# A change to a kernel

A Trainium2 kernel in raw Bass. Each change is traced through the code before it is run; then its result is given, and at the end why.

## The inputs

From the reference program:

~~~python
D_MODEL = 1024
BATCH = 1
SEQ = 1024
DEPTH = 1
CHUNK = 64
Q_BLOCK = 128
RET_HEADS = 4
RET_DK = 128
RET_DV = 256
RET_QK = RET_HEADS * RET_DK
RET_V = RET_HEADS * RET_DV
FOX_HEADS = 8
FOX_DH = 128
FOX_W = FOX_HEADS * FOX_DH
D_FF = (((8 * D_MODEL + 2) // 3 + 255) // 256) * 256
ROPE_THETA = 10000.0
EPS = 1e-6
SPLIT = (RET_QK, RET_QK, RET_V, RET_V, FOX_W, FOX_W, FOX_W, FOX_HEADS, D_MODEL, D_MODEL)
D_IN = 2 * RET_QK + 2 * RET_V + 3 * FOX_W + FOX_HEADS + 2 * D_MODEL
kernel_name = "hybrid_retention_fox_gated_block"
_drawn_inputs = setup_inputs
def setup_inputs(seed: int = 0) -> dict:
    key = jax.random.key(seed)
    ks = jax.random.split(key, 16)
    f32 = jnp.float32
    L, D = DEPTH, D_MODEL
    nrm = lambda k, shape, fan: jax.random.normal(k, shape, f32) * (fan ** -0.5)
    return {
        "x": jax.random.normal(ks[0], (BATCH, SEQ, D), f32),
        "c": jax.random.normal(ks[1], (BATCH, D), f32),
        "ada_w": nrm(ks[2], (L, D, 6 * D), D) * 0.5,
        "ada_b": 0.01 * jax.random.normal(ks[3], (L, 6 * D), f32),
        "norm1_w": 1.0 + 0.01 * jax.random.normal(ks[4], (L, D), f32),
        "w_in": nrm(ks[5], (L, D, D_IN), D),
        "b_f": 1.0 + 3.0 * jax.random.uniform(ks[6], (L, FOX_HEADS), f32),
        "ret_proj": nrm(ks[7], (L, RET_V, D), RET_V),
        "fox_proj": nrm(ks[8], (L, FOX_W, D), FOX_W),
        "w_out": nrm(ks[9], (L, D, D), D),
        "norm2_w": 1.0 + 0.01 * jax.random.normal(ks[10], (L, D), f32),
        "w_gate": nrm(ks[11], (L, D, D_FF), D),
        "w_up": nrm(ks[12], (L, D, D_FF), D),
        "w_down": nrm(ks[13], (L, D_FF, D), D_FF),
        "norm_f_w": 1.0 + 0.01 * jax.random.normal(ks[14], (D,), f32),
    }
def setup_inputs(seed=0):
    import zlib
    import numpy as np
    out = dict(_drawn_inputs(seed))
    spreads = {}
    factors = {'ada_b': 5.68, 'norm1_w': 8.0, 'norm2_w': 8.0, 'norm_f_w': 5.761}
    for name, (base, spread) in spreads.items():
        noise = np.random.default_rng([zlib.crc32(name.encode()), seed]).standard_normal(out[name].shape)
        drawn = base * np.exp(spread * noise) if base else spread * noise
        out[name] = __import__('jax').numpy.asarray(drawn.astype(out[name].dtype))
    for name, factor in factors.items():
        out[name] = (out[name] * factor).astype(out[name].dtype)
    return out
~~~

## The kernel

This version passes the check below. Parts that the changes do not touch are left out, as marked.

~~~python
import concourse.bass as bass
from concourse import mybir
from contextlib import ExitStack
import numpy as np
F32 = mybir.dt.float32
F32R = mybir.dt.float32r
ALU = mybir.AluOpType
ACT = mybir.ActivationFunctionType
P = 128
D = 1024
S = 1024
KT = D // P
TT = S // P
HALF = 512
RH, DK, DV, CHUNK = 4, 128, 256, 64
FH, DH = 8, 128
# ... lines 17 to 22 left out
RET_TILES = 8
T_RET = 0
T_FF = T_RET + RET_TILES * RH
T_FOX = T_FF + 3
FOX_TILES = 4
T_WO = T_FOX + FOX_TILES * (FH - 1) + 2
SLOTS = 4
PAIR_TILES = 6
# ... lines 31 to 33 left out
CHUNKS = [(0, 3), (3, 4), (7, 4)]
RC = P + 4
def host_constants():
    half = DK // 2
# ... lines 38 to 57 left out
def hybrid_block(nc, x, c, ada_w, ada_b, norm1_w, w_in, b_f, ret_proj, fox_proj, w_out, norm2_w,
# ... lines 59 to 76 left out
    with ctx:
        def sb(name, shape, dt=F32, stack=ctx):
            return stack.enter_context(nc.sbuf_tensor("b_" + name, shape, dt))
        def sem(name):
            return ctx.enter_context(nc.semaphore(name))
        def f(ap):
            return ap.bitcast(F32)
        ps = ctx.enter_context(nc.psum_tensor("ps", [P, 8, HALF], F32))
# ... lines 85 to 92 left out
        spare = sb("spare", [P, 1])
        cvec = sb("cvec", [P, KT])
        cact = sb("cact", [P, KT])
        bf = sb("bf", [FH, 1])
# ... lines 97 to 100 left out
        def carve(kb):
            st = ExitStack()
            sb(f"pad{next(pads)}", [P, kb * 256], F32, st)
            return st
        st = ExitStack()
# ... lines 106 to 108 left out
        st.close()
        act_q = [None] * Q7
        for q, kb in enumerate((64, 80, 168, 184, 200, 136, 152)):
            st = carve(kb)
            act_q[q] = sb(f"act_q{q}", [P, 2, KT // 2, HALF], F32R, st)
            st.close()
        st = carve(96)
        quad_t = sb("quad_t", [P, 4, HALF], F32, st)
        st.close()
# ... lines 118 to 123 stand in the diff
        st = carve(96)
        fb = sb("fb", [P, 3, 2, HALF], F32, st)
        snap = sb("snap", [P, 3, HALF], F32, st)
        cb = sb("cb", [P, 3, HALF], F32, st)
        fsum = sb("fsum", [P, 2, HALF], F32, st)
        fu = sb("fu", [P, 3, 2, HALF], F32R, st)
        st.close()
        st = carve(96)
        kept = sb("kept", [P, 20, HALF], F32R, st)
        st.close()
        da, db = [None] * 3, [None] * 3
        for n, (ka, kb) in enumerate(((64, 80), (168, 184), (200, 136))):
            st = carve(ka)
            da[n] = sb(f"da{n}", [P, 4, 2, HALF], F32R, st)
            st.close()
            st = carve(kb)
            db[n] = sb(f"db{n}", [P, 2, 4, HALF], F32R, st)
            st.close()
        dr = [None] * 4
        for n, kb in enumerate((40, 48, 56, 32)):
            st = carve(kb)
            dr[n] = sb(f"dr{n}", [P, 4, HALF], F32, st)
            st.close()
        st = carve(152)
# ... lines 148 to 150 left out
        st = carve(108)
        dn3 = sb("dn3", [P, 4, HALF], F32, st)
        st.close()
        st = ExitStack()
        res2 = sb("res2", [P, TT, D], F32, st)
        st.close()
        st = carve(64)
# ... lines 158 to 160 left out
        hT = sb("hT", [P, 2, KT, S], F32R)
        w_split = sb("w_split", [P, SLOTS, 2, 1024], F32R)
# ... lines 163 to 169 left out
        st = ExitStack()
# ... lines 171 to 175 left out
        st = ExitStack()
# ... lines 177 to 185 left out
        gT = sb("gT", [P, 2, S], F32, st)
        rope = sb("rope", [P, 2, S], F32, st)
        rc = sb("rc", [P, RC], F32, st)
        rss = sb("rss", [P, 4, TT], F32, st)
        st.close()
        vT = vt_ro[:, :].rearrange("p (e s) -> p e s", e=2)
        ro = vt_ro[:, :].rearrange("p (b e) -> p b e", e=DV)
        st = ExitStack()
        fq2 = sb("fq2", [P, 2, S], F32R, st)
        fk2 = sb("fk2", [P, 2, S], F32R, st)
        fv2 = sb("fv2", [P, 2, TT, DH], F32R, st)
        fvT = sb("fvT", [P, S], F32, st)
        probs = sb("probs", [P, TT * (TT + 1) // 2 * P], F32, st)
        pT2 = sb("pT2", [P, 3, 2, HALF], F32R, st)
        fy2 = sb("fy2", [P, 2, S], F32R, st)
        negf = sb("negf", [P, S], F32, st)
        smax = sb("smax", [P, 5, TT], F32, st)
        wd = sb("wd", [P, 2, D], F32, st)
        wd_sum = sb("wd_sum", [P, HALF], F32, st)
# ... lines 205 to 214 stand in the diff
        f2 = sb("f2", [P, 2, 2, S], F32R, st)
        ga = sb("ga", [P, 2, HALF], F32, st)
        gb = sb("gb", [P, 2, HALF], F32, st)
        fin = sb("fin", [P, 2, HALF], F32, st)
        mret = sb("mret", [P, 2, S], F32, st)
        grow = sb("grow", [P, D], F32, st)
        st.close()
# ... lines 222 to 224 left out
        w_hi = [sem(f"w_hi{i}") for i in range(SLOTS)]
        w_ready = [sem(f"w_ready{i}") for i in range(SLOTS)]
        w_used = [sem(f"w_used{i}") for i in range(SLOTS)]
# ... lines 228 to 245 left out
        n_tr, n_hi, n_lo = (sem(f"n_{k}") for k in ("tr", "hi", "lo"))
# ... lines 247 to 250 left out
        r_job, r_sw, r_m, r_chain, r_rot, r_hi, r_qk = (
            sem(f"r_{k}") for k in ("job", "sw", "m", "chain", "rot", "hi", "qk"))
        r_v, r_g, r_sc, r_st, r_sthi, r_stlo = (sem(f"r_{k}") for k in ("v", "g", "sc", "st", "sthi", "stlo"))
        r_tr, r_trhi, r_trlo = (sem(f"r_{k}") for k in ("tr", "trhi", "trlo"))
        r_inc, r_state, r_stahi, r_stalo = (sem(f"r_{k}") for k in ("inc", "state", "stahi", "stalo"))
        r_out, r_ro, r_ss, r_ms, r_rt, r_rg, r_ron = (
            sem(f"r_{k}") for k in ("out", "ro", "ss", "ms", "rt", "rg", "ron"))
# ... lines 258 to 263 stand in the diff
            sem(f"a_{k}") for k in ("job", "qkhi", "qk", "v", "tr", "vhi", "vlo"))
        a_nf, a_s, a_t, a_neg, a_e, a_r, a_p = (sem(f"a_{k}") for k in ("nf", "s", "t", "neg", "e", "r", "p"))
        a_pt, a_pthi, a_ptlo, a_pv, a_yhi, a_ylo, a_pj, a_acc = (
            sem(f"a_{k}") for k in ("pt", "pthi", "ptlo", "pv", "yhi", "ylo", "pj", "acc"))
        pair_sems = {k: {n: sem(f"{k}_{n}") for n in (
            "job", "ga", "gm", "gb", "gbm", "f", "hi", "lo", "pj", "acc", "grow")} for k in "o"}
# ... lines 270 to 284 left out
        AFTER_QK = 4 * RH
        h_sum, h_hi, h_lo, x_sum = r_sc, r_st, r_sthi, r_stlo
        AFTER_ST = 2 * RH
# ... lines 288 to 329 left out
        def loaded(c):
            m0, n_m = CHUNKS[c]
# ... lines 332 to 338 left out
        PAIRS = FT // 2
# ... lines 340 to 362 left out
        def down_raw(eng, g):
# ... lines 364 to 374 left out
            m0, n_m = CHUNKS[c]
            eng.dma_start(dr[g % 4][:, 0:n_m], down_units_d[l, m0:m0 + n_m].rearrange("m p c -> p m c")).then_inc(d_raw[g % 4], 16)
        def down_units(eng, c, l):
# ... lines 378 to 382 left out
            m0, n_m = loaded(c)
# ... lines 384 to 400 left out
        def _(sp):
# ... lines 402 to 426 left out
            def load(src, base, j, it=0, per=0, cols=True):
                n = base + j
                slot, turn = slot_turn(base, j - 2, it, per)
                if not isinstance(turn, int) or n >= 2:
                    sp.wait_ge(w_ready[slot], turn + 1)
                dst = w_stage[:, n % 2, :]
                if cols:
                    dst = dst.rearrange("p (k c) -> p k c", c=P)
# ... lines 435 to 468 left out
            def wd_load(m):
                src = wdown[ds(m * 2 * P, 2 * P), :].rearrange("(e p) d -> p e d", p=P)
# ... lines 471 to 473 left out
            def wd_store(m):
                def store(l, made, src):
                    dst = down_rows[ds((m + l * PAIRS) * P, P), :]
# ... lines 477 to 529 left out
            slot, turn = slot_turn(T_WO, 4 + PAIR_TILES * (KT // 2 - 2) + 3)
# ... lines 531 to 578 left out
        def _(pool):
            pool.memset(ada_acc[:, :], 0.0).then_inc(s_azero, 1)
            def split(base, j, it=0, per=0, scaled=False):
                slot, turn = slot_turn(base, j, it, per)
                n = base + j
                src = w_stage[:, n % 2, :]
                hi, lo = w_split[:, slot, 0, :], w_split[:, slot, 1, :]
                pool.wait_ge(w_loaded[n % 2], 16 * (it * (per // 2) + n // 2) + 16)
                if scaled:
                    pool.tensor_tensor(src, src, grow[:, :], ALU.mult).then_inc(w_g, 1)
                return slot, turn, src, hi, lo
            def finish(base, j, part):
                slot, turn, src, hi, lo = part
                if may_follow(turn):
                    pool.wait_ge(w_used[slot], turn)
                pool.tensor_tensor(spare[0:1, :], src[0:1, 0:1], src[0:1, 0:1], ALU.add)
                pool.tensor_scalar(hi, src, 1.0, None, ALU.mult).then_inc(w_hi[slot], 1)
                pool.wait_ge(w_hi[slot], turn + 1)
                pool.tensor_tensor(lo, src, f(hi), ALU.subtract).then_inc(w_ready[slot], 1)
            def tile(base, j, it=0, per=0):
                finish(base, j, split(base, j, it, per))
            def scaled_tile(base, j, count, it=0, per=0):
                part = split(base, j, it, per, scaled=True)
                pool.wait_ge(w_g, count)
# ... lines 603 to 606 left out
            for ch in range(2):
                pool.memset(ada_acc2[:, ch, :], 0.0).then_inc(s_azero, 1)
            for j in range(4, RET_TILES):
                tile(T_RET, j)
# ... lines 611 to 617 stand in the diff
                pool.memset(macc[:, k, :], 0.0).then_inc(s_mzero, 1)
            pool.wait_ge(s_grow2, 16)
            def wd_make(m):
                made = 6 * m
                b11, b12, b21, b22 = wd_block(0, 0), wd_block(0, 1), wd_block(1, 0), wd_block(1, 1)
                pool.wait_ge(wd_in, 16 * m + 16)
                pool.tensor_tensor(wd[:, 0, :], wd[:, 0, :], grow2[:, :], ALU.mult).then_inc(wd_made, 1)
                pool.wait_ge(wd_made, made + 1)
                pool.tensor_tensor(wd_sum[:, :], b12, b11, ALU.subtract).then_inc(wd_made, 1)
                pool.tensor_tensor(wd[:, 1, :], wd[:, 1, :], grow2[:, :], ALU.mult).then_inc(wd_made, 1)
                pool.wait_ge(wd_made, made + 3)
                pool.tensor_tensor(b12, b22, b12, ALU.subtract).then_inc(wd_made, 1)
                pool.wait_ge(wd_out[0], 32 * m + 32)
                pool.tensor_tensor(b11, b22, wd_sum[:, :], ALU.subtract).then_inc(wd_made, 1)
                pool.wait_ge(wd_made, made + 5)
                pool.tensor_tensor(b21, b21, b11, ALU.subtract).then_inc(wd_made, 1)
            with pool.Fori(0, WD_TWICE) as h:
# ... lines 635 to 640 left out
            with pool.Fori(WD_TWICE, FH - 1) as h:
# ... lines 642 to 648 left out
            def pair_splits(base, pairs, sems, scaled_before):
# ... lines 650 to 667 left out
                for half in range(2):
                    pool.wait_ge(sems["ga"], n + half + 1)
                    pool.tensor_tensor(ga[:, half, :], ga[:, half, :], mret[:, 1, half * HALF:(half + 1) * HALF],
                                       ALU.mult).then_inc(sems["gm"], 1)
                part = split(end, 1, scaled=True)
                pool.wait_ge(sems["f"], n)
                for half in range(2):
                    pool.wait_ge(sems["gb"], n + half + 1)
                    pool.tensor_tensor(gb[:, half, :], gb[:, half, :], macc[:, KT - 1, half * HALF:(half + 1) * HALF],
                                       ALU.mult).then_inc(sems["gbm"], 1)
                    pool.wait_ge(sems["gbm"], n + half + 1)
                    pool.wait_ge(sems["gm"], n + half + 1)
                    pool.wait_ge(sems["lo"], n + half - 1)
                    pool.tensor_tensor(fin[:, half, :], ga[:, half, :], gb[:, half, :], ALU.add).then_inc(sems["f"], 1)
# ... lines 682 to 723 left out
        def _(pe):
            def mm(o, l, r, start, stop):
                return pe.matmul(o, l, r, start=start, stop=stop)
# ... lines 727 to 732 left out
            def blk(t):
                return slice(t * P, (t + 1) * P)
            def job_part(bank, place, half, m0, m1):
                for m in range(m0, m1):
                    k, which = m // 3, m % 3
                    w = w_split[:, place[0], int(which == 2), blk(k)]
                    a = hT[:, int(which == 1), k, half * HALF:(half + 1) * HALF]
                    last = mm(ps[:, bank, :], w, a, m == 0, m == 23)
                return last
            def job_end(last, half, place, s):
                last.then_inc(s if half == 0 else w_used[place[0]], 1)
            def job(bank, place, half, s):
                if half == 0:
                    pe.wait_ge(w_ready[place[0]], place[1] + 1)
                job_end(job_part(bank, place, half, 0, 24), half, place, s)
# ... lines 748 to 757 left out
            def first_jobs(places):
                for place in places:
                    pe.wait_ge(w_ready[place[0]], place[1] + 1)
                for half in range(2):
# ... lines 762 to 767 left out
                    for j in range(2):
                        job_end(last[j], half, places[j], r_job)
            pe.wait_ge(s_const, 80)
            pe.wait_ge(s_identr, 3)
            def vectors(n):
                pe.wait_ge(s_aused, (n + 1) * KT)
                for b in range(KT):
                    at = ada_cols(n * KT).start + b * P
                    last = mm(ps[:, n, b:b + 1], ada_acc[:, at:at + P], ones[:, :], True, True)
# ... lines 777 to 781 left out
            def later_vectors():
# ... lines 783 to 786 left out
                for b in range(KT, 3 * KT):
                    mm(ps[:, 0, b:b + 1], ada_acc2[:, b // 16, blk(b % 16)], ones[:, :], True, True)
                for r, at in enumerate((0, D)):
                    for q in range(2):
                        last = mm(ps[0:1, 4 + 2 * r + q, :], ones[:, :],
                                  ada_acc2[:, r, at + q * HALF:at + (q + 1) * HALF], True, True)
                last.then_inc(s_mod, 1)
# ... lines 794 to 800 stand in the diff
                    u = 2 * j + half
                    if u < 2:
                        pe.wait_ge(r_g, h * 4)
                    elif u < 6:
                        pe.wait_ge(r_m, h * 4 + (2 * u - 7 if first else u - 1))
# ... lines 806 to 809 left out
                    job(u % 2, place[j], half, r_job)
                if first:
                    pe.wait_ge(s_modT, 2)
                    first_jobs(place[0:2])
                else:
                    rest_begun(place[0], r_job)
                    ret_job(0, 1)
                for j in (1, 2):
                    if not (first and j == 1):
# ... lines 819 to 837 left out
                for n in range(4):
                    e, q = n // 2, n % 2
                    if n == 0:
                        pe.wait_ge(w_ready[place[4][0]], place[4][1] + 1)
# ... lines 842 to 878 left out
                pe.wait_ge(w_ready[place[5][0]], place[5][1] + 1)
                pe.wait_ge(r_g, h * 4 + 1)
                job_part(0, place[5], 0, 0, 16)
# ... lines 882 to 884 left out
                job_end(job_part(0, place[5], 0, 16, 24), 0, place[5], r_job)
# ... lines 886 to 888 left out
                job_part(1, place[5], 1, 0, 18)
                for u in range(4):
# ... lines 891 to 895 left out
                    for b in range(4):
                        last = pe.transpose(ps[:, 2 + e, blk(b)], ro[:, 4 * q + b, blk(e)], ident)
                    last.then_inc(r_rtr, 1)
                    if u == 1:
                        job_end(job_part(1, place[5], 1, 18, 24), 1, place[5], None)
                if first:
                    later_vectors()
                pe.wait_ge(w_ready[following[0]], following[1] + 1)
# ... lines 904 to 910 stand in the diff
                    q, k = u // KT, u % KT
                    if k == 0:
                        pe.wait_ge(r_ylo, h * 4 + 2 * q + 2)
                    if first and u == 0:
# ... lines 915 to 917 left out
                    for e in range(2):
                        slot = place[6 + e][0]
                        last = product(ps[:, 4 + u % 4, :], pair(w_split[:, slot], blk(k)),
                                       pair(kst[:, e], slice(q * HALF, (q + 1) * HALF)), e == 0, e == 1)
                        if u == 15:
                            last.then_inc(w_used[slot], 1)
# ... lines 924 to 935 stand in the diff
                        pe.wait_ge(g_z, half + 1)
                    else:
                        pe.wait_ge(a_qk, half + 1)
                    job(half, place[j], half, a_job)
            pe.wait_ge(r_ym, 4 * RH)
            pe.wait_ge(r_acc, 16 * RH)
            steps = [(0, s) for s in range(4)] + [(1, s) for s in range(8)]
            def fox_head(base, h, more):
# ... lines 944 to 947 left out
                def v_transposes(q):
                    pe.wait_ge(a_v, h * 2 + q + 1)
                    for b in range(4):
                        last = pe.transpose(ps[:, 6 + q, blk(b)], fvT[:, blk(4 * q + b)], ident)
                    last.then_inc(a_tr, 1)
                p_wo = slot_turn(T_WO, 0)
                def next_part(m0, m1):
                    if not more:
                        for m in range(m0, m1):
                            half, at = m // 24, m % 24
                            if at == 0 and half == 0:
                                pe.wait_ge(w_ready[p_wo[0]], p_wo[1] + 1)
                            if at == 0:
                                pe.wait_ge(a_v, h * 2 + half + 1)
                            last = job_part(half, p_wo, half, at, at + 1)
                            if at == 23:
                                job_end(last, half, p_wo, pair_sems["o"]["job"])
                        return
                    for m in range(m0, m1):
                        j, half, at = m // 48, m // 24 % 2, m % 24
                        if at == 0:
                            if half == 0:
                                pe.wait_ge(w_ready[p_next[j][0]], p_next[j][1] + 1)
# ... lines 971 to 978 left out
                pe.wait_ge(w_ready[p_v[0]], p_v[1] + 1)
# ... lines 980 to 998 left out
                def p_transposes(n):
# ... lines 1000 to 1004 left out
                    for t in range(max(4 * g, s), 4 * g + 4):
                        at = (t * (t + 1) // 2 + s) * P
# ... lines 1007 to 1023 left out
                slot, turn = p_out
# ... lines 1025 to 1039 left out
            def pair_stage(base, pairs, s, bread):
                def first(e, which, i, place):
# ... lines 1042 to 1046 left out
                def second(i, places):
                    def part(u, e):
                        t, q = u // 2, u % 2
                        slot = places[e][0]
# ... lines 1051 to 1185 left out
        def _(act):
            def half_of(buf, half):
                return buf[:, half * HALF:(half + 1) * HALF]
# ... lines 1189 to 1193 left out
            def norm_rows(n, rows, xn, ready=None, scale=True, skip=()):
                for t in range(TT + 2):
# ... lines 1196 to 1203 left out
                    if t >= 2 and scale and t - 2 not in skip:
                        act.wait_ge(n_r, n * TT + t - 1)
                        act.activation(xn[:, t - 2, :], rows[:, t - 2, :], ACT.Copy,
                                       scale=stat[:, 3, t - 2:t - 1]).then_inc(n_xn, 1)
            def norm_hi():
                act.wait_ge(s_amul, 1)
                act.wait_ge(s_modT, 2)
                for u in range(1, 16, 2):
                    k = norm_unit(u)[1]
                    act.wait_ge(n_tr, u + 1)
                    act.activation(turned(u), ps[:, 4 + u % 4, :].rearrange("p (b c) -> p b c", c=P), ACT.Identity,
                                   scale=amul[:, k:k + 1], bias=modT[:, k:k + 1]).then_inc(n_tmp[1], 1)
# ... lines 1216 to 1230 left out
            def ret_head(h, first):
# ... lines 1232 to 1246 left out
                def out_copy(b):
                    act.wait_ge(r_out, h * 8 + b + 1)
                    act.activation(ro[:, b, :], ps[:, 6 + b % 2, 0:DV], ACT.Copy).then_inc(r_ro, 1)
# ... lines 1250 to 1253 left out
                for i, u in enumerate(turn_order(first)):
# ... lines 1255 to 1259 left out
                    act.activation(rsw[P // 2:P, :], ps[0:P // 2, bank, :], ACT.Copy).then_inc(r_sw, 1)
                    act.wait_ge(r_rot, h * 4 + i + 1)
                    dst = rq2[:, 0, :] if j == 0 else kst[:, 0, 0, :]
                    act.activation(half_of(dst, half), rm[:, i % 2, :], ACT.Copy).then_inc(r_hi, 1)
                v_copy(2)
                for q in range(2):
                    act.wait_ge(r_st, h * 2 + q + 1)
                    act.activation(half_of(kst[:, 1, 0], q), rm[:, q, :], ACT.Copy).then_inc(r_sthi, 1)
                v_copy(3)
                for q in range(2):
                    act.wait_ge(r_tr, h * 6 + q + 1)
                    act.activation(kd2[:, 0, 4 * q:4 * q + 4, :],
                                   ps[:, 2 + q, :].rearrange("p (b d) -> p b d", d=P), ACT.Copy,
                                   scale=rc[:, P:P + 1]).then_inc(r_trhi, 1)
                for n in range(4):
                    e, q = n // 2, n % 2
                    act.wait_ge(r_tr, h * 6 + n + 3)
                    act.activation(rv2[:, 0, 4 * q:4 * q + 4, e * P:(e + 1) * P],
                                   ps[:, 2 + q, :].rearrange("p (b d) -> p b d", d=P), ACT.Copy).then_inc(r_trhi, 1)
# ... lines 1279 to 1298 left out
                for u in range(4):
# ... lines 1300 to 1303 left out
                    act.activation(half_of(kst[:, e, 0], q), rm[:, u % 2, :], ACT.Copy).then_inc(r_yhi, 1)
                if first:
# ... lines 1306 to 1309 left out
            ret_head(0, True)
            with act.Fori(0, RH - 1) as i:
                ret_head(i + 1, False)
            act.wait_ge(r_const, 32 + 16 * RH)
            act.wait_ge(r_acc, 16 * RH)
            act.dma_start(ret_merge, macc[:, :, :].rearrange("p k s -> p (k s)")).then_inc(r_spill, 16)
# ... lines 1316 to 1329 stand in the diff
                act.activation(half_of((fq2, fk2)[j][:, 0], half), ps[:, half, :], ACT.Copy,
                               scale=DH ** -0.5 if j == 0 else 1.0).then_inc(a_qkhi, 1)
            for n in range(4):
                qk_hi(n, 0, 1, place[1:])
            act.wait_ge(g_scan, SCANNED)
# ... lines 1335 to 1337 left out
            def fox_head(base, h, more):
# ... lines 1339 to 1341 left out
                def v_copy(half):
                    unit_wait(a_job, h * 3 + 3, half, p_v)
                    act.activation(half_of(fvT, half), ps[:, half, :], ACT.Copy).then_inc(a_v, 1)
                def v_hi(q):
                    act.wait_ge(a_tr, h * 2 + q + 1)
                    act.activation(fv2[:, 0, 4 * q:4 * q + 4, :],
                                   ps[:, 6 + q, :].rearrange("p (b d) -> p b d", d=P), ACT.Copy).then_inc(a_vhi, 1)
                for t in range(TT):
# ... lines 1350 to 1352 left out
                    at = t * (t + 1) // 2 * P
                    p = probs[:, at:at + (t + 1) * P]
# ... lines 1355 to 1360 left out
                def y_hi(g):
                    act.wait_ge(a_pv, h * 12 + (4, 12)[g])
                    act.activation(half_of(fy2[:, 0], g), ps[:, 6 + g, :], ACT.Copy).then_inc(a_yhi, 1)
                for n, (g, s) in enumerate([(0, s) for s in range(4)] + [(1, s) for s in range(8)]):
# ... lines 1365 to 1368 left out
                    act.activation(pT2[:, n % 3, 0, c0:], ps[:, 4 + n % 2, c0:], ACT.Copy).then_inc(a_pthi, 1)
# ... lines 1370 to 1379 left out
            act.wait_ge(a_acc, 16 * FH + 1)
            act.dma_start(grow[:, :], g_rows[0:1, :].partition_broadcast(P)).then_inc(pair_sems["o"]["grow"], 16)
            for e in range(2):
                act.dma_start(mret[:, e, :], ret_merge[:, e * S:(e + 1) * S]).then_inc(o_mret[e], 16)
            act.dma_start(resid[:, :, :], x_v).then_inc(s_xagain, 16)
            def sigmoids(i, e, which, place, s):
                for half in range(2):
                    n = 4 * i + 2 * e + half
                    unit_wait(s["job"], 4 * i + 2 * e + 1 + which, half, place)
                    if which == 0 and n >= 2:
                        act.wait_ge(s["f"], n - 1)
                    act.activation((ga, gb)[which][:, half, :], ps[:, 2 * which + half, :], ACT.Sigmoid).then_inc(
# ... lines 1392 to 1400 left out
            def weight_hi(n):
# ... lines 1402 to 1405 left out
                if u in (0, 3, 6):
                    act.wait_ge(u_raw[p % 2], 32 * (p // 2) + 32)
                    j, e = {0: (0, 0), 3: (0, 1), 6: (1, 1)}[u]
                    src = r[:, j, 4 * e:4 * e + 4, :].rearrange("p k c -> p (k c)")
                elif u in (1, 2):
                    act.wait_ge(u_sum, AFTER_QK + 4 * p + u)
                    src = wsum[:, u - 1, :]
                else:
                    act.wait_ge(u_sum, AFTER_QK + 4 * p + u - 1)
                    src = r[:, 5 - u, 4 * (u - 4):4 * (u - 4) + 4, :].rearrange("p k c -> p (k c)")
# ... lines 1416 to 1419 left out
                elif n >= 8:
                    slot, turn = slot_turn(T_WO, 4 + PAIR_TILES * (KT // 2 - 1) + 1)
                    act.wait_ge(w_used[slot], turn + 1)
                act.activation(wu[:, n % RING, 0, :], src, ACT.Copy).then_inc(u_hi, 1)
            def pair_act(base, pairs, s, body, before):
                first = [slot_turn(base, j) for j in range(4)]
# ... lines 1426 to 1454 left out
            def mod_block(d):
                act.wait_ge(h_tr, AFTER_QK + KT + d + 1)
                act.activation(macc[:, 4:8, d * P:(d + 1) * P], ps[:, 4 + d % 4, :].rearrange("p (b c) -> p b c", c=P),
                               ACT.Identity, scale=amul[:, d:d + 1],
                               bias=modT[:, 3 * KT + d:3 * KT + d + 1]).then_inc(h_mda, 1)
# ... lines 1460 to 1482 left out
            def f_hi(m, l):
# ... lines 1484 to 1491 left out
                if m == LAST:
                    src = (x[:, 0], y[:, 0], fsum[:, 0], fsum[:, 1], x[:, 1], fb[:, 1, 0], y[:, 1])[l]
# ... lines 1494 to 1500 left out
                src = (x[:, 0], y[:, 0], fsum[:, 0], fsum[:, 1], x[:, 1], y[:, 0], y[:, 1])[l]
# ... lines 1502 to 1620 left out
        def _(dve):
            def half_of(buf, half):
                return buf[:, half * HALF:(half + 1) * HALF]
            def tt(o, a, b, op):
                return dve.tensor_tensor(o, a, b, op)
            def lo(dst_lo, value, dst_hi):
# ... lines 1627 to 1685 left out
            def ada_sums(first, units):
                for n in units if first else ():
# ... lines 1688 to 1691 left out
                    if n < early:
                        dve.wait_ge(s_early[n], 16)
                        src = ada_early[n]
                    else:
                        dve.wait_ge(s_aload2[n % 2], 16 * ((n - early) // 2) + 16)
                        src = ada_ring2[:, n % 2, :]
# ... lines 1698 to 1701 left out
            def ret_head(h, first):
# ... lines 1703 to 1747 left out
                for n in range(4):
                    e, q = n // 2, n % 2
                    at = (slice(None), slice(4 * q, 4 * q + 4), slice(e * P, (e + 1) * P))
                    dve.wait_ge(r_trhi, h * 6 + n + 3)
                    lo(rv2[:, 1][at], ps[:, 2 + q, :].rearrange("p (b d) -> p b d", d=P),
                       rv2[:, 0][at]).then_inc(r_trlo, 1)
                def state_step(b):
# ... lines 1755 to 1758 left out
                    else:
                        dve.scalar_tensor_tensor(out=state, in0=state, scalar=rc[:, P + 3:P + 4],
                                                 in1=ps[:, 4 + b % 2, 0:DV], op0=ALU.mult,
                                                 op1=ALU.add).then_inc(r_state, 1)
                    dve.wait_ge(r_stahi, h * 7 + b + 1)
                    lo(state2[:, b % 3, 1, :], state, state2[:, b % 3, 0, :]).then_inc(r_stalo, 1)
# ... lines 1765 to 1768 left out
                dve.tensor_scalar(rss[:, 1, :], rss[:, 0, :], rc[:, P + 2:P + 3], EPS,
                                  ALU.mult, ALU.add).then_inc(r_ms, 1)
# ... lines 1771 to 1773 left out
                dve.tensor_scalar(rss[:, 3, :], rss[:, 3, :], rc[:, P + 1:P + 2], None, ALU.mult).then_inc(r_rg, 1)
                dve.wait_ge(r_rg, h * 2 + 2)
                for q in range(2):
                    o = ro[:, 4 * q:4 * q + 4, :]
                    tt(o, o, rss[:, 3, 4 * q:4 * q + 4].unsqueeze(2).to_broadcast([P, 4, DV]),
                       ALU.mult).then_inc(r_ron, 1)
                ada_sums(first, [14, 15])
                def y_lo(u):
                    q, e = u // 2, u % 2
                    dve.wait_ge(r_yhi, h * 4 + u + 1)
                    lo(half_of(kst[:, e, 1], q), rm[:, u % 2, :], half_of(kst[:, e, 0], q)).then_inc(r_ylo, 1)
                for u in range(4):
# ... lines 1786 to 1792 left out
                    tt(rm[:, u % 2, :], ps[:, 2 + e, :], half_of(gT[:, e], q), ALU.mult).then_inc(r_ym, 1)
# ... lines 1794 to 1796 left out
                if first:
# ... lines 1798 to 1802 left out
                for u in range(16):
# ... lines 1804 to 1806 left out
                    else:
                        dve.wait_ge(w_used[place[7][0]], place[7][1] + 1)
                    o = half_of(macc[:, k], q)
                    if first:
                        if u == 4:
                            dve.wait_ge(s_rowout, 16)
                        dve.tensor_copy(o, ps[:, 4 + u % 4, :]).then_inc(r_acc, 1)
                    else:
                        tt(o, ps[:, 4 + u % 4, :], o, ALU.add).then_inc(r_acc, 1)
# ... lines 1816 to 1849 stand in the diff
                   tots[0][:, 15:47].unsqueeze(2).to_broadcast([FH, 32, 32]), ALU.add).then_inc(g_scan, 1)
            def fox_qk_lo(n, count):
                j, half = n // 2, n % 2
                buf = (fq2, fk2)[j]
                dve.wait_ge(a_qkhi, count)
# ... lines 1855 to 1867 stand in the diff
                def normed(t):
                    at = t * (t + 1) // 2 * P
                    dve.wait_ge(a_e, h * 8 + t + 1)
                    dve.reciprocal(smax[:, 3, t:t + 1], smax[:, 2, t:t + 1]).then_inc(a_r, 1)
                    dve.wait_ge(a_r, h * 8 + t + 1)
                    p = probs[:, at:at + (t + 1) * P]
                    dve.tensor_scalar(p, p, smax[:, 3, t:t + 1], None, ALU.mult).then_inc(a_p, 1)
                def v_lo(q):
                    dve.wait_ge(a_vhi, h * 2 + q + 1)
                    lo(fv2[:, 1, 4 * q:4 * q + 4, :], ps[:, 6 + q, :].rearrange("p (b d) -> p b d", d=P),
# ... lines 1878 to 1880 left out
                for t in range(TT):
                    n, at = (t + 1) * P, t * (t + 1) // 2 * P
                    dve.wait_ge(a_s, h * 8 + t + 1)
                    own = scores[:, t * P:n]
                    tt(own, own, causal_s[:, :], ALU.add).then_inc(a_masked, 1)
                    dve.wait_ge(a_masked, h * 8 + t + 1)
                    dve.tensor_copy(smax[:, 4, t:t + 1], ps[:, 2, 0:1])
                    dve.tensor_tensor_reduce(probs[:, at:at + n], scores[:, :n], negf[:, :n], 1.0, -3.0e38,
                                             ALU.add, ALU.max, smax[:, 0, t:t + 1]).then_inc(a_t, 1)
                    dve.wait_ge(a_t, h * 8 + t + 1)
                    dve.tensor_scalar(smax[:, 1, t:t + 1], smax[:, 0, t:t + 1], -1.0, None,
                                      ALU.mult).then_inc(a_neg, 1)
# ... lines 1893 to 1896 left out
                def y_lo(g):
                    dve.wait_ge(a_yhi, h * 2 + g + 1)
                    lo(half_of(fy2[:, 1], g), ps[:, 6 + g, :], half_of(fy2[:, 0], g)).then_inc(a_ylo, 1)
                for n, (g, s) in enumerate([(0, s) for s in range(4)] + [(1, s) for s in range(8)]):
                    c0 = max(0, s - 4 * g) * P
                    dve.wait_ge(a_pthi, h * 12 + n + 1)
                    lo(pT2[:, n % 3, 1, c0:], ps[:, 4 + n % 2, c0:], pT2[:, n % 3, 0, c0:]).then_inc(a_ptlo, 1)
# ... lines 1904 to 1911 left out
                slot, turn = slot_turn(base, 3 if more else 1, h, FOX_TILES)
                for u in range(16):
# ... lines 1914 to 1918 left out
                    else:
                        dve.wait_ge(w_used[slot], turn + 1)
                    o = half_of(macc[:, k], q)
                    tt(o, ps[:, 2 + u % 4, :], o, ALU.add).then_inc(a_acc, 1)
# ... lines 1923 to 1977 left out
            def pair_dve(base, pairs, s, body, after):
                col = 1 if base == T_WO else 2
                dve.memset(begun[:, col:col + 1], 0.0).then_inc(s["acc"], 1)
                first = [slot_turn(base, j) for j in range(4)]
# ... lines 1982 to 2064 left out
            def f_lo(m, l):
# ... lines 2066 to 2069 left out
                if m == LAST:
                    src = (x[:, 0], y[:, 0], fsum[:, 0], fsum[:, 1], x[:, 1], fb[:, 1, 0], y[:, 1])[l]
# ... lines 2072 to 2075 left out
                src = (x[:, 0], y[:, 0], fsum[:, 0], fsum[:, 1], x[:, 1], y[:, 0], y[:, 1])[l]
# ... lines 2077 to 2177 left out
            for c in range(len(CHUNKS)):
                last = c == len(CHUNKS) - 1
                for l in range(Q7):
# ... lines 2181 to 2184 left out
                    at = 24 * c
# ... lines 2186 to 2235 left out
~~~

## The check

Each version is built for the chip and then run in the instruction-level simulator with its race detector on. The run must end, and the outputs must be finite and agree with the reference within bounds. A version can fail by a data race, a semaphore race, a deadlock, NaN or inf, wrong values, a read of memory that it has not written, or a refusal by the build. The simulator fills memory that was never written with NaN and refuses most reads of bytes that still belong to an earlier tile.

## Change 1, to the kernel above

~~~diff
--- before.py
+++ after.py
@@ -118,6 +118,9 @@
         st = carve(32)
         f2x = sb("f2x", [P, 2, S], F32R, st)
         st.close()
+        st = carve(194)
+        scanned = sb("scanned", [P, 2 * S], F32, st)
+        st.close()
         st = carve(216)
         nfrow = sb("nfrow", [P, D], F32, st)
         st.close()
@@ -205,10 +208,12 @@
         grow2 = sb("grow2", [P, D], F32, st)
         st.close()
         fz = probs[0:FH, 0:3 * S].rearrange("p (a s) -> p a s", a=3)
-        runs = [probs[0:FH, at:at + 32 * 48].rearrange("p (n w) -> p n w", w=48) for at in (3 * S, 0)]
-        tots = [probs[0:FH, 2 * S + at:2 * S + at + 48] for at in (0, 48)]
+        scan_area = scanned[0:FH, :]
+        runs = [a.rearrange("p (n w) -> p n w", w=48) for a in (probs[0:FH, 3 * S:3 * S + 32 * 48], scan_area[:, 0:32 * 48])]
+        tots = [scan_area[:, 32 * 48 + at:32 * 48 + at + 48] for at in (0, 48)]
         fcum = probs[0:FH, 3 * S:4 * S]
-        SCANNED = 16
+        SCANNED = 22
+        FF_LOW = 32
         st = ExitStack()
         resid = sb("resid", [P, TT, D], F32, st)
         ntmp = sb("ntmp", [P, 4, HALF], F32, st)
@@ -258,6 +263,7 @@
         r_rtr, r_ym, r_yhi, r_ylo, r_pj, r_acc = (sem(f"r_{k}") for k in ("rtr", "ym", "yhi", "ylo", "pj", "acc"))
         r_spill = sem("r_spill")
         a_masked = sem("a_masked")
+        g_sum = sem("g_sum")
         g_job, g_z, g_abs, g_exp, g_ln, g_scan, g_store = (
             sem(f"g_{k}") for k in ("job", "z", "abs", "exp", "ln", "scan", "store"))
         a_job, a_qkhi, a_qk, a_v, a_tr, a_vhi, a_vlo = (
@@ -611,7 +617,17 @@
             with pool.Fori(0, RH - 1) as i:
                 for j in range(RET_TILES):
                     tile(T_RET, j, i + 1, RET_TILES)
-            for j in range(3):
+            def forget_tile():
+                slot, turn, src, hi, lo = split(T_FF, 0)
+                pool.wait_ge(w_used[slot], turn)
+                pool.tensor_tensor(spare[0:1, :], src[0:1, 0:1], src[0:1, 0:1], ALU.add)
+                pool.tensor_scalar(hi, src, 1.0, None, ALU.mult).then_inc(w_hi[slot], 1)
+                pool.wait_ge(w_hi[slot], turn + 1)
+                by_block = hi.rearrange("p (k c) -> p k c", c=P)
+                pool.tensor_tensor(by_block[:, :, FF_LOW:FF_LOW + FH], src.rearrange("p (k c) -> p k c", c=P)[:, :, 0:FH],
+                                   f(by_block[:, :, 0:FH]), ALU.subtract).then_inc(w_ready[slot], 1)
+            forget_tile()
+            for j in (1, 2):
                 tile(T_FF, j)
             pool.wait_ge(r_spill, 16)
             for k in range(KT):
@@ -794,7 +810,14 @@
             BEGUN = 16
             def rest_begun(place, s):
                 job_end(job_part(0, place, 0, BEGUN, 24), 0, place, s)
-            def ret_head(h, first):
+            FF_BEGUN = 14
+            def forget_part(place, half, m0, m1):
+                for m in range(m0, m1):
+                    k, which = m // 2, m % 2
+                    last = mm(ps[:, half, :], w_split[:, place[0], 0, blk(k)],
+                              hT[:, which, k, half * HALF:(half + 1) * HALF], m == 0, m == 2 * KT - 1)
+                return last
+            def ret_head(h, first, forget=False):
                 place = [slot_turn(T_RET, j, h, RET_TILES) for j in range(RET_TILES)]
                 following = slot_turn(T_RET, RET_TILES, h, RET_TILES)
                 def ret_job(j, half):
@@ -904,7 +927,10 @@
                 pe.wait_ge(r_g, h * 4 + 3)
                 if first:
                     pe.wait_ge(s_modT, 3)
-                job_part(0, following, 0, 0, BEGUN)
+                if forget:
+                    forget_part(following, 0, 0, FF_BEGUN)
+                else:
+                    job_part(0, following, 0, 0, BEGUN)
                 for slot, turn in place[6:]:
                     pe.wait_ge(w_ready[slot], turn + 1)
                 for u in range(16):
@@ -924,12 +950,13 @@
                     if u < 15:
                         last.then_inc(r_pj, 1)
             ret_head(0, True)
-            with pe.Fori(0, RH - 1) as i:
+            with pe.Fori(0, RH - 2) as i:
                 ret_head(i + 1, False)
+            ret_head(RH - 1, False, True)
             place = [slot_turn(T_FF, j) for j in range(3)]
             pe.wait_ge(r_g, 4 * RH)
-            rest_begun(place[0], g_job)
-            job(1, place[0], 1, g_job)
+            job_end(forget_part(place[0], 0, FF_BEGUN, 2 * KT), 0, place[0], g_job)
+            job_end(forget_part(place[0], 1, 0, 2 * KT), 1, place[0], g_job)
             for j in (1, 2):
                 for half in range(2):
                     if j == 1:
@@ -1316,14 +1343,15 @@
             place = [slot_turn(T_FF, j) for j in range(3)]
             for half in range(2):
                 unit_wait(g_job, 1, half, place[0])
+                act.activation(half_of(fz[:, 1], half), ps[FF_LOW:FF_LOW + FH, half, :], ACT.Copy)
                 act.activation(half_of(fz[:, 0], half), ps[0:FH, half, :], ACT.Identity,
                                bias=bf[:, 0:1]).then_inc(g_z, 1)
-            act.wait_ge(g_z, 2)
-            act.activation(fz[:, 1, :], fz[:, 0, :], ACT.Abs).then_inc(g_abs, 1)
-            act.wait_ge(g_abs, 1)
-            act.activation(fz[:, 2, :], fz[:, 1, :], ACT.Exp, scale=-1.0).then_inc(g_exp, 1)
-            act.wait_ge(g_exp, 1)
-            act.activation(fz[:, 1, :], fz[:, 2, :], ACT.Ln, bias=1.0).then_inc(g_ln, 1)
+                act.wait_ge(g_sum, half + 1)
+                act.activation(half_of(fz[:, 1], half), half_of(fz[:, 0], half), ACT.Abs).then_inc(g_abs, 1)
+                act.wait_ge(g_abs, half + 1)
+                act.activation(half_of(fz[:, 2], half), half_of(fz[:, 1], half), ACT.Exp, scale=-1.0).then_inc(g_exp, 1)
+                act.wait_ge(g_exp, half + 1)
+                act.activation(half_of(fz[:, 1], half), half_of(fz[:, 2], half), ACT.Ln, bias=1.0).then_inc(g_ln, 1)
             def qk_hi(n, base_count, job_count, p_of):
                 j, half = n // 2, n % 2
                 unit_wait(a_job, job_count + j, half, p_of[j])
@@ -1816,34 +1844,33 @@
             ret_head(0, True)
             with dve.Fori(0, RH - 1) as i:
                 ret_head(i + 1, False)
-            dve.wait_ge(g_abs, 1)
-            dve.tensor_scalar(fz[:, 0, :], fz[:, 0, :], 0.0, None, ALU.min).then_inc(g_scan, 1)
-            dve.memset(runs[0][:, :, 0:16], 0.0).then_inc(g_scan, 1)
-            def scan_start():
-                dve.wait_ge(g_ln, 1)
-                dve.wait_ge(g_scan, 2)
-                tt(runs[0][:, :, 16:48], fz[:, 1, :].rearrange("p (n w) -> p n w", w=32),
-                   fz[:, 0, :].rearrange("p (n w) -> p n w", w=32), ALU.subtract).then_inc(g_scan, 1)
-                dve.wait_ge(g_scan, 3)
-                dve.memset(runs[1][:, :, 0:16], 0.0)
-                for half in range(2):
-                    last = dve.memset(tots[half][:, 0:16], 0.0)
-                last.then_inc(g_scan, 1)
-            def scan(levels):
+            def forget_sum(half):
+                dve.wait_ge(g_z, half + 1)
+                tt(half_of(fz[:, 0], half), half_of(fz[:, 0], half), half_of(fz[:, 1], half), ALU.add).then_inc(g_sum, 1)
+            def forget_min(half):
+                dve.wait_ge(g_abs, half + 1)
+                dve.tensor_scalar(half_of(fz[:, 0], half), half_of(fz[:, 0], half), 0.0, None, ALU.min).then_inc(g_scan, 1)
+            def runs_of(half, i, at):
+                return runs[i][:, 16 * half:16 * half + 16, 16 - at:48 - at]
+            def scan_start(half, count):
+                dve.wait_ge(g_ln, half + 1)
+                dve.wait_ge(g_scan, count)
+                tt(runs_of(half, 0, 0), half_of(fz[:, 1], half).rearrange("p (n w) -> p n w", w=32),
+                   half_of(fz[:, 0], half).rearrange("p (n w) -> p n w", w=32), ALU.subtract).then_inc(g_scan, 1)
+            def scan(half, levels, count):
                 for lv in levels:
-                    d = 1 << lv
-                    src, dst = runs[lv % 2], runs[1 - lv % 2]
-                    dve.wait_ge(g_scan, 4 + lv)
-                    tt(dst[:, :, 16:48], src[:, :, 16:48], src[:, :, 16 - d:48 - d], ALU.add).then_inc(g_scan, 1)
+                    src, dst = lv % 2, 1 - lv % 2
+                    dve.wait_ge(g_scan, count + lv - levels[0])
+                    tt(runs_of(half, dst, 0), runs_of(half, src, 0), runs_of(half, src, 1 << lv), ALU.add).then_inc(g_scan, 1)
             def scan_totals():
-                dve.wait_ge(g_scan, 9)
+                dve.wait_ge(g_scan, 15)
                 tt(tots[1][:, 16:48], runs[1][:, :, 47], tots[0][:, 15:16].to_broadcast([FH, 32]), ALU.add).then_inc(g_scan, 1)
                 for lv in range(4):
                     d = 1 << lv
                     src, dst = tots[1 - lv % 2], tots[lv % 2]
-                    dve.wait_ge(g_scan, 10 + lv)
+                    dve.wait_ge(g_scan, 16 + lv)
                     tt(dst[:, 16:48], src[:, 16:48], src[:, 16 - d:48 - d], ALU.add).then_inc(g_scan, 1)
-                dve.wait_ge(g_scan, 14)
+                dve.wait_ge(g_scan, 20)
                 tt(tots[0][:, 16:48], tots[1][:, 16:48], tots[1][:, 0:32], ALU.add).then_inc(g_scan, 1)
                 dve.wait_ge(g_scan, SCANNED - 1)
                 tt(fcum.rearrange("p (n w) -> p n w", w=32), runs[1][:, :, 16:48],
@@ -1855,13 +1882,24 @@
                 dve.scalar_tensor_tensor(out=half_of(buf[:, 1], half), in0=ps[:, half, :],
                                          scalar=DH ** -0.5 if j == 0 else 1.0, in1=f(half_of(buf[:, 0], half)),
                                          op0=ALU.mult, op1=ALU.subtract).then_inc(a_qk, 1)
-            scan_start()
-            scan(range(2))
+            forget_sum(0)
+            for i in range(2):
+                dve.memset(runs[i][:, :, 0:16], 0.0)
+            for half in range(2):
+                last = dve.memset(tots[half][:, 0:16], 0.0)
+            last.then_inc(g_scan, 1)
+            forget_min(0)
+            scan_start(0, 2)
+            scan(0, range(2), 3)
+            forget_sum(1)
+            scan(0, range(2, 4), 5)
+            forget_min(1)
+            scan(0, range(4, 5), 8)
+            scan_start(1, 9)
+            scan(1, range(5), 10)
             fox_qk_lo(0, 1)
-            scan(range(2, 4))
+            scan_totals()
             fox_qk_lo(1, 2)
-            scan(range(4, 5))
-            scan_totals()
             fox_qk_lo(2, 3)
             fox_qk_lo(3, 4)
             def fox_head(base, h, more):
~~~

### Trace

1. The diff in order.
 - `scanned` [P, 2*S] F32 at `carve(194)`.
 - `runs[1]` and `tots` move from `probs` into `scanned`. `SCANNED` goes 16 to 22, and `FF_LOW = 32` is new.
 - New semaphore `g_sum`.
 - Pool: `forget_tile` replaces `tile(T_FF, 0)` and packs the low part into columns 32:40 of each hi block.
 - PE: `forget_part` has 16 matmuls per half instead of 24. Head 3 is peeled out of the loop with `forget=True`.
 - ACT: a Copy from `ps[32:40]`, then the Abs/Exp/Ln chain per half.
 - DVE: `forget_sum`, per-half min, start and scan, and a new interleave with `fox_qk_lo`.

2. Space for `scanned`. The pad is 194*256*4 B = 194 KiB and the tile is 8 KiB, so it ends at 202 KiB above the same base. `nfrow` at 216 + 4 = 220 KiB already fits. No overflow.

3. Who else owns those bytes? Later tiles such as `act_q` and `db` at 184 and 200 belong to later stages. The fox stack sizes in KiB are fq2 8, fk2 8, fv2 8, fvT 4, probs 18, pT2 12, so `fy2` starts 58 KiB into the stack. With a stack base near 136 (hT 64, w_split 32, stage 8, macc 32; some of these lines are left out), 194 falls on `fy2`. A small shift would touch `pT2` or `negf`. `fy2` is first written by ACT's `y_hi`, after `act.wait_ge(g_scan, SCANNED)`. The `pT2` writes come after that wait too, and `negf` carries the scan's own result. So the later side is ordered.

4. The earlier side: could a retention tile at 194 to 202 still be read when DVE memsets `runs[1]`? That memset follows `forget_sum(0)`, which waits `g_z >= 1`. ACT reaches `g_z` only after `r_const` 32+16*RH (loads landed) and `r_acc` 16*RH (DVE accumulation complete), and `g_job` comes after PE's last retention product. The same facts cover ACT's earlier write of `fz[:, 1]` and the earlier memset of `runs[0]`. Ordered.

5. Pool tile. T_FF = 32, so slot 0, turn 8. `split` waits for the load; then `w_used[slot]` 8 frees the slot. Hi is written and `w_hi` waited to 9. The subtract reads `src[..., 0:8]` and `hi[..., 0:8]` and writes `hi[..., 32:40]`: [128, 8, 8] on all three, disjoint from its input, SBUF only, legal for GpSimd. `w_ready` rises once, so the stage buffer's release and the slot's counts are unchanged. The unwritten lo half of the slot is not read, since `forget_part` always takes index 0. Every block k gets its low columns.

6. Is the product complete? Output rows 0:8 hold hi*(xhi + xlo), and rows 32:40 hold lo*(xhi + xlo). Their sum contains all three old terms and one more. The other rows are finite leftovers that nobody reads. Values hold.

7. PE accumulation. `following` for h=3 is n = 3*8+8 = 32, the same slot and turn, and its `w_ready` is waited to 9. Trips m=0..13 open bank 0 with start at m=0, and retention products then use banks 4 to 7. Next come m=14, 15 with stop at 15 (2*KT-1). Bank 1 runs m=0..15 after `r_g` 16. Half 0 raises `g_job` and half 1 raises `w_used[0]`, as the old `job_end` did. The loop runs i=0,1 for heads 1 and 2, then head 3 runs with integer counts. Each head appears once.

8. ACT bank reads. The Copy takes PSUM partitions 32:40 to SBUF 0:8, and the Identity takes 0:8. PE overwrites a bank only after `g_z >= half+1`. The Copy carries no increment; does the Identity's cover it? The Trainium skill's PSUM page states that the ScalarE queue is strict FIFO, and both are engine instructions, so the Copy stands ahead of the signalled one. The partition move has the form of `rsw[P // 2:P] <- ps[0:P // 2]`, quadrant-aligned on both sides. No new bank conflict.

9. Cross-engine chain for half 0:
 - Copy to fz1 and Identity to fz0, then g_z=1.
 - DVE adds, g_sum=1.
 - ACT waits for it, Abs overwrites fz1, g_abs=1.
 - DVE min in place on fz0, while ACT does Exp to fz2 and Ln to fz1, g_ln=1.
 DVE has finished reading fz1 before Abs writes it, and ACT has finished reading fz0 before min writes it. Half 1 touches columns 512:1024 only.

10. `g_scan` by hand: tots memset 1, min(0) 2, start(0) waits 2 and makes 3, lv0 waits 3 and makes 4, lv1 5, lv2 waits 5 and makes 6, lv3 7, min(1) 8, lv4 waits 8 and makes 9, start(1) waits 9 and makes 10, five levels wait 10..14 and make 15. Totals: wait 15 makes 16, four levels make 20, wait 20 makes 21, wait 21 makes 22. That equals `SCANNED`, and only DVE increments it, in queue order.

11. Are the unsignalled memsets covered for same-engine reads of the pads? The signalled tots memset follows them on the FIFO, and the scans wait beyond 1. The sum's own result reaches min through g_sum, ACT and g_abs.

12. Scan geometry. Half h takes runs 16h..16h+15. Level 4 reads columns 0:32 of `runs[0]`, whose zeros sit in 0:16, and writes `runs[1]` 16:48. Column 47 of all 32 runs is then final. `tots` at 1536:1632 fits in 2048. `fcum` overwrites `runs[0]`, by then dead. The value scanned is ln(1+e^-|z|) - min(z,0), as before.

13. Deadlock? DVE's `forget_sum(1)` needs g_z 2. ACT produces that after half 0's Ln, which needs only g_sum 1. PE's half 1 needs no DVE scan. DVE then passes min(1) and both scans before `fox_qk_lo(0)`. ACT's third `qk_hi` needs a PE job gated by `a_qk` 1, which that call supplies. ACT waits for 22 only after its four `qk_hi`. The order closes without a cycle.

14. What remains: the total of semaphores with `g_sum` (aliases such as `h_sum = r_sc` hint at thrift, but the count cannot be formed) and hidden waits on `g_scan`, whose text is left out. The riskiest new access is the `runs[1]` memset in `scanned`. It is closed by `dve.wait_ge(g_z, half + 1)` behind ACT's `r_acc` and `r_const` waits on one side, and by ACT's wait for `SCANNED` on the other. With no fault on the printed lines, a pass is the forecast.

Verdict before the run: it passes the check (chance of passing: 84 in 100).

### Result

The version passed the check.

## Why change 1 passed

A near version failed with a data race:

~~~text
RaceCondition: Single-core race (core 0)
WRITE(b_probs) without proper synchronization with prior op READ(b_probs) which is DVE instruction #353, but this WRITE is only synchronized with DVE instructions through #352.
Prior Instruction I-12107 : DVE TensorTensor wait:S[g_z]>=1 out=[dt.float32@b_probs_set:[[4608, 8], [1, 512]]] in=[dt.float32@b_probs_set:[[4608, 8], [1, 512]], dt.float32@b_probs_set+1024:[[4608, 8], [1, 512]]] op=AluOpType.add  update:S[g_sum]++1
Current Instruction I-12109 : DVE Memset out=[dt.float32@b_probs_set:[[4608, 8], [48, 32], [1, 16]]] mode=Const constant=0 
~~~

From that version to this one:

~~~diff
--- before.py
+++ after.py
@@ -119,4 +119,7 @@
         f2x = sb("f2x", [P, 2, S], F32R, st)
         st.close()
+        st = carve(194)
+        scanned = sb("scanned", [P, 2 * S], F32, st)
+        st.close()
         st = carve(216)
         nfrow = sb("nfrow", [P, D], F32, st)
@@ -206,6 +209,7 @@
         st.close()
         fz = probs[0:FH, 0:3 * S].rearrange("p (a s) -> p a s", a=3)
-        runs = [probs[0:FH, at:at + 32 * 48].rearrange("p (n w) -> p n w", w=48) for at in (3 * S, 0)]
-        tots = [probs[0:FH, 2 * S + at:2 * S + at + 48] for at in (0, 48)]
+        scan_area = scanned[0:FH, :]
+        runs = [a.rearrange("p (n w) -> p n w", w=48) for a in (probs[0:FH, 3 * S:3 * S + 32 * 48], scan_area[:, 0:32 * 48])]
+        tots = [scan_area[:, 32 * 48 + at:32 * 48 + at + 48] for at in (0, 48)]
         fcum = probs[0:FH, 3 * S:4 * S]
         SCANNED = 22
~~~

The easiest place to break is the early clearing of the scan's pads. `forget_sum(0)` is followed, with no wait between, by `dve.memset(runs[i][:, :, 0:16], 0.0)`. At that point `fz` is live: half 0's sum is in flight, and half 1's logits are still to be summed. The line that keeps this right is `runs = [...]`, whose second buffer is `scan_area[:, 0:32 * 48]`, inside `scanned`. `runs[0]` is at columns 3072 to 4607 of `probs`, beyond `fz`, which ends at 3071.

In the near version `runs[1]` began at column 0 of `probs`. Its pads are columns 48n to 48n+15, and those for n = 0 to 10 lie inside the 0 to 511 that `forget_sum(0)` reads and writes. The message shows this pair: I-12107, the add that raises `g_sum`, and I-12109, the memset with steps 48 and 32 blocks at offset 0. It says that the memset is synchronized only through DVE #352, while the add is #353.

A wait alone would not have saved the values: `runs[1]` covered columns 0 to 1535, so half 0's scan would overwrite half 1's input in `fz[:, 0]` (not run). `tots` at 2048 also lay on `fz[:, 2]`. The rule, a DVE write over bytes that an earlier DVE instruction reads needs a wait or an explicit drain, comes from the message, which reports a write after a read; the VectorE page's stale-read warning is about the neighbouring case, a same-engine read after a write.

On a chip. No chip run of this version is shown, and a pass in the simulator leaves that open.

The trace in hindsight. The forecast was right. Steps 4, 9 and 10 carried it: the byte ownership of `scanned`, the per-half chain, and the `g_scan` counts, which recount to 1, 2, 3, 5, 7, 8, 9, 10, 15, 20, 21, 22. The trace never compared the new `runs[1]` with its old place over `fz`, so it missed why the move was needed; step 14 named the right memset but weighed it only against other tiles' users. Step 3's base "near 136" and its word on `negf`, and step 5's slot and turn, rest on left-out lines. The result settles, for the checker, step 14's doubts about the semaphore total and hidden `g_scan` waits, and the unsignalled Copy and memsets of steps 8 and 11.

To carry over. When a whole-buffer computation is split into halves and its setup memsets move earlier, compare the scratch buffers' columns with every input half still live or in flight, even on the same engine. Check both the missing wait and the bytes that no wait could save.
